# A change to a kernel

A Trainium2 kernel in Tile. Each change is traced through the code before it is run; then its result is given, and at the end why.

## The inputs

From the reference program:

~~~python
D_MODEL = 1024
BATCH = 1
SEQ = 256
DEPTH = 2
GRID_W = 64
CTX_LEN = 256
EPS = 1e-6
DIFF_HEADS = 6
DIFF_DH = 64
DIFF_QK = DIFF_HEADS * 2 * DIFF_DH
DIFF_V = DIFF_HEADS * 2 * DIFF_DH
FOURIER_GROUPS = 4
FOURIER_GC = 64
FOURIER_W = FOURIER_GROUPS * FOURIER_GC
EVEN_IN = 2 * DIFF_QK + DIFF_V + FOURIER_W
EVEN_MIX = DIFF_V + FOURIER_W
Q_BLOCK = 128
ROPE_BASE = 10000.0
ROPE_PAIRS = DIFF_DH // 4
CHUNK = 128
SGU_GROUPS = 8
SGU_GC = 128
SGU_W = SGU_GROUPS * SGU_GC
ODD_IN = 2 * SGU_W
PEER_HEADS = 8
N_KEYS = 128
N_EXPERTS = N_KEYS * N_KEYS
PEER_TOPK = 16
PEER_DQ = 256
PEER_HALF = PEER_DQ // 2
PEER_BLOCK = 128
N_EVEN = (DEPTH + 1) // 2
N_ODD = DEPTH // 2
kernel_name = 'hybrid_diffattn_fourier_sgu_peer_dit'
_drawn_inputs = setup_inputs
def setup_inputs(seed: int = 0) -> dict:
    key = jax.random.key(seed)
    ks = jax.random.split(key, 24)
    D = D_MODEL
    def nrm(k, shape, s):
        return jax.random.normal(k, shape, jnp.float32) * s
    return {
        'x': nrm(ks[0], (BATCH, SEQ, D), 1.0),
        'c': nrm(ks[1], (BATCH, D), 1.0),
        'ctx': nrm(ks[2], (BATCH, CTX_LEN, D), 1.0),
        'c_ctx': nrm(ks[3], (D,), 1.0),
        'ada_w': nrm(ks[4], (DEPTH, D, 6 * D), 0.5 * D ** -0.5),
        'ada_b': nrm(ks[5], (DEPTH, 6 * D), 0.02),
        'norm1_g': 1.0 + nrm(ks[6], (DEPTH, D), 0.02),
        'norm2_g': 1.0 + nrm(ks[7], (DEPTH, D), 0.02),
        'final_g': 1.0 + nrm(ks[8], (D,), 0.02),
        'even_w_in': nrm(ks[9], (N_EVEN, D, EVEN_IN), D ** -0.5),
        'even_w_out': nrm(ks[10], (N_EVEN, EVEN_MIX, D), EVEN_MIX ** -0.5),
        'diff_lambda': nrm(ks[11], (N_EVEN, 4, DIFF_DH), 0.1),
        'diff_norm_g': 1.0 + nrm(ks[12], (N_EVEN, 2 * DIFF_DH), 0.02),
        'odd_w_in': nrm(ks[13], (N_ODD, D, ODD_IN), D ** -0.5),
        'odd_b_in': nrm(ks[14], (N_ODD, ODD_IN), 0.02),
        'sgu_norm_g': 1.0 + nrm(ks[15], (N_ODD, SGU_W), 0.02),
        'sgu_w': nrm(ks[16], (N_ODD, SGU_GROUPS, CHUNK, CHUNK), 0.5 * CHUNK ** -0.5),
        'sgu_b': 1.0 + nrm(ks[17], (N_ODD, SGU_GROUPS, CHUNK), 0.02),
        'odd_w_out': nrm(ks[18], (N_ODD, SGU_W, D), SGU_W ** -0.5),
        'peer_wq': nrm(ks[19], (DEPTH, D, PEER_HEADS * PEER_DQ), D ** -0.5),
        'peer_keys': nrm(ks[20], (DEPTH, PEER_HEADS, 2, N_KEYS, PEER_HALF), PEER_HALF ** -0.5),
        'peer_u': nrm(ks[21], (DEPTH, N_EXPERTS, D), D ** -0.5),
        'peer_v': nrm(ks[22], (DEPTH, N_EXPERTS, D), 0.5),
    }
def setup_inputs(seed=0):
    import zlib
    import numpy as np
    out = dict(_drawn_inputs(seed))
    spreads = {}
    factors = {'norm1_g': 4.394,
     'norm2_g': 9.095,
     'final_g': 9.051,
     'diff_norm_g': 6.034,
     'odd_b_in': 7.672,
     'sgu_norm_g': 50.073,
     'sgu_b': 26.782}
    for name, (base, spread) in spreads.items():
        noise = np.random.default_rng([zlib.crc32(name.encode()), seed]).standard_normal(out[name].shape)
        drawn = base * np.exp(spread * noise) if base else spread * noise
        out[name] = jnp.asarray(drawn.astype(out[name].dtype))
    for name, factor in factors.items():
        out[name] = (out[name] * factor).astype(out[name].dtype)
    return out
~~~

## The kernel

This version passes the check below. Parts that the changes do not touch are left out, as marked.

~~~python
import math
from contextlib import ExitStack
import numpy as np
import concourse.bass as bass
import concourse.tile as tile
from concourse import mybir
from concourse._compat import with_exitstack
F32 = mybir.dt.float32
F32R = mybir.dt.float32r
F16 = mybir.dt.float16
I32 = mybir.dt.int32
U32 = mybir.dt.uint32
AF = mybir.ActivationFunctionType
OP = mybir.AluOpType
AX = mybir.AxisListType
PSUM = bass.MemoryType.PSUM
P = 128
D = 1024
KT = 8
T = 256
W = T + 2
LATE = 4
EPS = 1e-6
NEG = -3.0e38
LAM_INIT = 0.8 - 0.6 * math.exp(0.0)
C_NORM = 0
C_ADAB = C_NORM + 5 * 8
C_HEADG = C_ADAB + 2 * 48
C_BU = C_HEADG + 1
C_SGUG = C_BU + 8
C_END = C_SGUG + 8
K_PERM = 0
K_COS = K_PERM + 128
K_SIN = K_COS + 256
K_DFT = K_SIN + 256
K_CH = K_DFT + 1024
K_IOTA = K_CH + 256
K_END = K_IOTA + 128
K_ID = K_END
K_FOLD = K_ID + 128
RAW_BUFS = 4
HL_BUFS = 3
MIX_BUFS = 6
POOL_KT = 5
RT = 4
TB = 8
GSCALE = 16384.0
TAIL = "F0 s0 s1 s2 F1 s3 F2 F3 s4 fc u3 S t4 A n3 b d0 N S d1 v4 c1 u4 t5 c0 w00 v5 w11 w12 u5 n4 w06 w01 w03 n5 w13 S w04 w07 w16 w14 w05 w02 w15 w10 w17".split()
SGU = "V0 S V1 S R E0 E1 V2 S V3 S E2 E3 V4 S V5 S E4 E5 V6 S V7 S E6 E7 r m0 m1 U6 S G6 U7 S G7 N p0 x0 p1 x1 l0 p2 x2 l1 p3 x3 l2 w00 w10 p4 x4 l3 w01 w11 p5 x5 l4 w02 w12 p6 x6 l5 w03 w13 p7 x7 l6 w04 w14 l7 S w05 w15 w06 w16 w07 w17".split()
START = "Lc Lx M0 sc M1 M2 M3 M4 M5 sx ic ix b S M6 S rc nc2 nc1 nc0 rx nc6 nx1 nx2 nc3 M7 nx0 nx3 C0 S nx4 M8 S Dc0 M9 S Dx0 Q000 M10 nx5 S Q010 M11 nc4 M12 Q020 nx7 S nc5 M13 Q030 M14 nc7 M15 nx6 C1 Q100 S Lk Q110 Dx1 Dc1 a Q120 S Q021 Q130 Q121 Q001 S Q101 Q111 a S Q031 a a Q011 V0 Q131 a Q220 S Q200 a a K Q230 Q210 Q221 a S Q201 V1 a S Q231 S Q211 a V2".split()
HEADS = "k sum a turn ks a S score a q a rk a kc blend a qs values rq sc norm a S".split()
ADA_AT = list(range(68, 116, 6)) + list(range(132, 190, 4)) + list(range(190, 256, 2))
class Stream:
# ... lines 54 to 57 left out
        self.raw = {}
# ... lines 59 to 65 left out
        self.held = 1
        self.cur = 0
    def add(self, src, n, kind, pool=0):
        for i in range(n):
            self.specs.append((src[i], kind, pool))
    def load(self):
        while self.loaded < len(self.specs) and self.loaded < self.freed + RAW_BUFS:
            t = self.raw_pool.tile([P, 1024], F32, name="raw")
            self.nc.sync.dma_start(t, self.specs[self.loaded][0])
            self.raw[self.loaded] = t
            self.loaded += 1
    def _free(self, n):
        self.gone.add(n)
        while self.freed in self.gone:
            self.gone.remove(self.freed)
            self.freed += 1
        self.load()
    def _split(self, n):
        nc = self.nc
        raw = self.raw.pop(n)
        pool = self.hl_pools[self.specs[n][2]]
        hi = pool.tile([P, KT, P], F32R, name="whi")
        lo = pool.tile([P, KT, P], F32R, name="wlo")
# ... lines 89 to 115 left out
    def next(self):
        while callable(self.specs[self.pos][1]):
            self.pos += 1
        n = self.pos
        assert self.specs[n][1] == "split"
        if n not in self.hl:
            self.ahead()
        self.pos += 1
        self.cur = self.specs[n][2]
        return self.hl.pop(n)
    def next_raw(self):
        n = self.pos
        assert self.specs[n][1] == "raw"
        self.load()
        self.pos += 1
        return n, self.raw.pop(n)
@with_exitstack
def trunk(ctx, tc, a, out):
    nc = tc.nc
    ctx.enter_context(tc.manual_schedule())
    stat = ctx.enter_context(tc.tile_pool(name="stat", bufs=1))
    raws = ctx.enter_context(tc.tile_pool(name="raws", bufs=RAW_BUFS))
    hls = ctx.enter_context(tc.tile_pool(name="hls", bufs=HL_BUFS))
    ps = ctx.enter_context(tc.tile_pool(name="ps", bufs=2, space=PSUM))
    V, A_, G = nc.vector, nc.scalar, nc.gpsimd
    def mmb():
        return ps.tile([P, 512], F32, name="mm", bufs=2)
    def gb():
        return ps.tile([P, 512], F32, name="gg", bufs=2)
    def accb():
        return ps.tile([P, 512], F32, name="acc", bufs=4)
    S = Stream(nc, raws, hls)
# ... lines 148 to 160 left out
    def peer_specs(l):
        for i in range(2):
            S.add(a[f"wq{l}"][8 * i:8 * i + 8], 8, "split")
        for j, n in enumerate(("eu", "ev")):
            for i in range(128):
                S.add(a[f"{n}{l}"][i:i + 1], 1, "split")
                if l == 0 and i + 128 * j in ADA_AT:
                    S.add(a["ada1t"][ADA_AT.index(i + 128 * j):], 1, lambda u: ada.pair(u))
# ... lines 169 to 174 left out
    cT = stat.tile([P, KT, 2], F32, name="cT")
    A_.dma_start(cT, a["cT"])
    cols = stat.tile([P, C_END], F32, name="cols")
    x = stat.tile([P, KT, T], F32, name="x")
    ident = stat.tile([P, P], F32, name="ident")
    ones = stat.tile([P, 1], F32, name="ones")
    rep = stat.tile([P, P, RT], F16, name="rep")
    V.memset(ones, 1.0)
    mhalf = stat.tile([P, 2], F32, name="mhalf")
    V.memset(mhalf, -0.5)
    blocks = stat.tile([P, 96], F32, name="blocks")
    mod = stat.tile([P, 2, 48], F32, name="mod")
    sc1 = stat.tile([P, 8], F32, name="sc1")
    thi = stat.tile([P, KT, W], F32R, name="thi")
    tlo = stat.tile([P, KT, W], F32R, name="tlo")
    def ncol(i, n=1):
        return cols[:, i:i + n]
    cs = stat.tile([P, KT, 2], F32, name="cs")
    A_.activation(cs, cT, AF.Silu)
    def lin(p, unit, xhi, xlo, order=range(KT), first=True, last=True, n=T, passes=(0, 1, 2)):
        (whi, wlo), o = unit, p[:, :n]
        terms = (whi, xhi), (whi, xlo), (wlo, xhi)
        for j, k in enumerate(order):
            for i in passes:
                w, t = terms[i]
                nc.tensor.matmul(o, lhsT=w[:, k, :], rhs=t[:, k, :n], start=first and j == 0 and i == passes[0],
                                 stop=last and j == len(order) - 1 and i == passes[-1])
    def wide_part(o, part, act, kk, start, stop):
        (whi, wlo), (th, tl), k = part, act, kk % 4
        wh = whi[:, 2 * k:2 * k + 2, :].rearrange("p a c -> p (a c)")
        wl = wlo[:, 2 * k:2 * k + 2, :].rearrange("p a c -> p (a c)")
        nc.tensor.matmul(o, lhsT=th[:, kk, :], rhs=wh, start=start, stop=False, skip_group_check=True)
        nc.tensor.matmul(o, lhsT=th[:, kk, :], rhs=wl, start=False, stop=False, skip_group_check=True)
        nc.tensor.matmul(o, lhsT=tl[:, kk, :], rhs=wh, start=False, stop=stop, skip_group_check=True)
    def wide(outs, acts):
        for half in range(2):
            u = S.next()
            S.ahead()
            for k in range(4 * half, 4 * half + 4):
                for i, o in enumerate(outs):
                    wide_part(o, u, acts[i], k, k == 0 and i % 2 == 0, k == KT - 1 and i % 2 == 1)
    def sums(p, sq, first, last):
        for tt in range(2):
            nc.tensor.matmul(p[:, tt:tt + 1], lhsT=sq[:, tt * P:(tt + 1) * P], rhs=ones,
                             start=first and tt == 0, stop=last and tt == 1, skip_group_check=True)
    def inv_rms(pool, p, width):
        m = pool.tile([P, 4], F32, name="ir")
        V.tensor_scalar(m[:, 0:2], p[:, 0:2], 1.0 / width, EPS, op0=OP.mult, op1=OP.add)
        G.tensor_tensor(m[:, 2:4], m[:, 0:2], mhalf, op=OP.pow)
        return m[:, 2:4]
    def spread(r, bank=gb):
        p = bank()
        for tt in range(2):
            nc.tensor.matmul(p[:, tt * P:(tt + 1) * P], lhsT=r[:, tt:tt + 1].to_broadcast([P, P]), rhs=ident,
                             start=True, stop=True)
        return p[:, :T]
    class Norm:
        def __init__(self, pool, scale, shift, lag):
            self.pool, self.scale, self.shift, self.low, self.lag = pool, scale, shift, [], lag
            self.acc = pool.tile([P, T], F32, name="acc", bufs=1)
            both = shift[:, :, None].to_broadcast([P, KT, W - T])
            A_.activation(thi[:, :, T:], both, AF.Copy)
            V.tensor_tensor(tlo[:, :, T:], both, thi[:, :, T:].bitcast(F32), op=OP.subtract)
        def feed(self, k):
            sc = self.scale[:, k:k + 1]
            A_.activation(thi[:, k, :T], x[:, k, :], AF.Identity, scale=sc)
            self.low += [k]
            if len(self.low) > self.lag:
                self.lows(1)
            if not self.lag:
                self.square(k)
        def square(self, k):
            if k == 0:
                A_.activation(self.acc, x[:, k, :], AF.Square)
            else:
                sq = self.pool.tile([P, T], F32, name="sq", bufs=2)
                A_.activation(sq, x[:, k, :], AF.Square)
                (V if self.lag else G).tensor_tensor(self.acc, self.acc, sq, op=OP.add)
        def lows(self, n):
            for k in self.low[:n]:
                V.scalar_tensor_tensor(tlo[:, k, :T], x[:, k, :], self.scale[:, k:k + 1],
                                       thi[:, k, :T].bitcast(F32), op0=OP.mult, op1=OP.subtract)
            self.low = self.low[n:]
# ... lines 258 to 300 left out
        def total(self):
            p = gb()
            sums(p, self.acc, True, True)
            self.i = inv_rms(self.pool, p, D)
        def factor(self):
            self.r = self.pool.tile([P, T], F32, name="r", bufs=1)
            A_.activation(self.r, spread(self.i), AF.Copy)
        def scaled(self, k):
            t = self.pool.tile([P, T], F32, name="nt", bufs=6)
            V.scalar_tensor_tensor(t, x[:, k, :], self.scale[:, k:k + 1], self.r, op0=OP.mult, op1=OP.mult)
            return t
        def evict(self, p, i, evict):
            q = self.pool.tile([P, T + 1], F32, name="q")
            V.tensor_tensor(q[:, :T], p[i][:, :T], self.r, op=OP.mult)
            V.tensor_copy(q[:, T:], p[i][:, T:T + 1])
            evict(i, q[:, :T], q[:, T:])
    class LastNorm:
        def __init__(self, pool, g):
            self.pool, self.g, self.p = pool, g, gb()
            self.acc = [pool.tile([P, T], F32, name=f"acc{i}", bufs=1) for i in range(2)]
            self.o = pool.tile([P, KT, T], F32, name="fo", bufs=1)
            self.late = None
        def feed(self, k):
# ... lines 324 to 328 left out
            sq = self.pool.tile([P, T], F32, name="sq", bufs=4)
# ... lines 330 to 339 left out
        def end(self):
            p = spread(inv_rms(self.pool, self.p, D))
            r = self.pool.tile([P, T], F32, name="r", bufs=1)
            A_.activation(r, p, AF.Copy)
            for k in range(2):
                G.tensor_tensor(self.o[:, k, :], self.o[:, k, :], r, op=OP.mult)
            for k in (2, 3, 4, 5, 6, 7):
                V.scalar_tensor_tensor(self.o[:, k, :], x[:, k, :], self.g[:, k:k + 1], p, op0=OP.mult, op1=OP.mult)
                if k == 3:
                    self.store(2)
                    self.store(0)
                elif k % 2:
                    self.store(k - 1)
        def store(self, k):
            nc.sync.dma_start(out[:, k:k + 2, :], self.o[:, k:k + 2, :])
    class Ada:
        def __init__(self):
            self.n, self.done = 0, 0
        def folding(self, t):
            self.fold = t
            nc.sync.dma_start(t, a["consts"][:, K_FOLD:])
# ... lines 361 to 374 left out
        def pair(self, u):
            for j in range(2):
                self.add(u[:, 512 * j:512 * j + 512])
        def cols(self):
            o, n = 16 + 4 * self.done, 4 * (self.n // KT - self.done)
            r = blocks[:, :4 * n].rearrange("p (c b) -> p c b", b=4)
            p = gb()
            for b in range(4):
                nc.tensor.matmul(p[:, :n], lhsT=self.fold[:, 96 - 32 * b:224 - 32 * b], rhs=r[:, :, b],
                                 start=b == 0, stop=b == 3)
            V.tensor_tensor(mod.rearrange("p l c -> p (l c)")[:, o:o + n], p[:, :n], ncol(C_ADAB + o, n), op=OP.add)
            self.done = self.n // KT
    ada = Ada()
    class AdaLoads:
        def __init__(self, pool, bufs, lag, src):
            self.pool, self.bufs, self.lag, self.src = pool, bufs, lag, src
            self.tiles, self.loaded = {}, 0
            self.load(bufs)
        def load(self, upto):
            while self.loaded < min(upto, self.src.shape[0]):
                t = self.pool.tile([P, 512], F32, name="ada", bufs=self.bufs)
                nc.sync.dma_start(t, self.src[self.loaded])
                self.tiles[self.loaded] = t
                self.loaded += 1
        def step(self, n):
            for _ in range(n):
                if ada.n < self.src.shape[0]:
                    ada.add(self.tiles.pop(ada.n))
                    self.load(ada.n + self.bufs - self.lag)
    def mod_scale(o, sc, g):
        V.scalar_tensor_tensor(o, sc, 1.0, g, op0=OP.add, op1=OP.mult)
    def split_to(hi, lo, src):
        A_.activation(hi, src, AF.Copy)
        V.tensor_tensor(lo, src, hi.bitcast(F32), op=OP.subtract)
    def residual(nrm, d, p, gate):
        V.scalar_tensor_tensor(x[:, d, :], p, gate, x[:, d, :], op0=OP.mult, op1=OP.add)
        nrm.feed(d)
    with ExitStack() as mx:
        hst = ExitStack()
        hp = hst.enter_context(tc.tile_pool(name="m0h", bufs=1, side="right"))
        chi = hp.tile([P, KT, T], F32R, name="chi")
        clo = hp.tile([P, KT, T], F32R, name="clo")
        big = mx.enter_context(tc.tile_pool(name="m0", bufs=1))
        cst = big.tile([P, K_END], F32, name="cst")
        vt = big.tile([P, 4, 768], F32, name="vt")
        ft = big.tile([P, 2, 256], F32, name="ft")
        mhi = big.tile([P, KT, T], F32R, name="mhi")
        mlo = big.tile([P, KT, T], F32R, name="mlo")
        lamb = big.tile([P, 256], F32, name="lamb")
        ob = big.tile([P, 6, T], F32, name="ob")
        hg = big.tile([P, 1], F32, name="hg")
        with tc.tile_pool(name="m0n", bufs=2) as npl:
            xc = npl.tile([P, KT, T], F32, name="xc", bufs=1)
            A_.dma_start(cols, a["cols"])
            S.load()
            A_.dma_start(ident, a["consts"][:, K_ID:K_FOLD])
            sh = npl.tile([P, KT, 2], F32, name="sh", bufs=1)
            sc = npl.tile([P, KT, 2], F32, name="sc", bufs=1)
            b2 = npl.tile([P, 16, 2], F32, name="b2", bufs=1)
            xn = npl.tile([P, KT, T], F32, name="xn", bufs=1)
            csr = npl.tile([P, KT, 4], F32R, name="csr", bufs=1)
            A_.activation(csr[:, :, 0:2], cs, AF.Copy)
            V.tensor_tensor(csr[:, :, 2:4], cs, csr[:, :, 0:2].bitcast(F32), op=OP.subtract)
            rows = {}
            def modulation(n):
# ... lines 440 to 442 left out
                if c < 2:
                    m, u = S.next_raw()
                    u = u.rearrange("p (k c) -> p k c", k=2)
                    for k in range(2):
                        nc.tensor.matmul(rows[c][0:2, :], lhsT=cs[:, 2 * q + k, :], rhs=u[:, k, :],
                                         start=q == 0 and k == 0, stop=q == 3 and k == 1)
                    S._free(m)
                    return
                u = S.next()
                for k in range(2):
                    for j in range(2):
                        rhs = u[j].rearrange("p a b -> p (a b)")[:, k * 512:k * 512 + 512]
                        nc.tensor.matmul(rows[c][0:4, :], lhsT=csr[:, 2 * q + k, :], rhs=rhs,
                                         start=q == 0 and k == 0 and j == 0, stop=q == 3 and k == 1 and j == 1)
            def columns(half):
                w = 2 + 2 * half
                ar = npl.tile([4, 1024], F32, name="ar", bufs=1)
                A_.activation(ar[:w, 0:512], rows[2 * half][0:w, :], AF.Copy)
                A_.activation(ar[:w, 512:1024], rows[2 * half + 1][0:w, :], AF.Copy)
                p = gb()
                for n in range(8):
                    nc.tensor.transpose(p[:, w * n:w * n + w], ar[:w, n * P:(n + 1) * P], ident[0:w, 0:w])
                pv = p[:, :8 * w].rearrange("p (s c m) -> p s c m", s=2, m=w)
                k = slice(4 * half, 4 * half + 4)
                bias = b2.rearrange("p (s c) m -> p s c m", s=2)[:, :, k]
                for i, o in enumerate((sh, sc)):
                    V.tensor_tensor(o[:, k], pv[:, i, :, 0:2], bias[:, i], op=OP.add)
                    if half:
# ... lines 471 to 474 left out
            def square_sums(src):
                sq = npl.tile([P, KT, T], F32, name="sq")
                A_.activation(sq, src, AF.Square)
                for n in (4, 2, 1):
                    V.tensor_tensor(sq[:, :n, :], sq[:, :n, :], sq[:, n:2 * n, :], op=OP.add)
                return sq[:, 0, :]
            def inv(sq):
                p = gb()
                sums(p, sq, True, True)
                return inv_rms(npl, p, D)
            def rstd(r):
                t = npl.tile([P, T], F32, name="rstd")
                A_.activation(t, spread(r), AF.Copy)
                return t
            def normalize(eng, j, k):
                dst, src, r = ((xn, x, st.get("x")), (xc, xc, st.get("c")))[j]
                eng.tensor_tensor(dst[:, k, :], src[:, k, :], r, op=OP.mult)
            def modulate(half, js):
                late = []
                for j, src, hi, lo in (((0, xn, thi, tlo), (1, xc, chi, clo))[js],):
                    for k in range(4 * half, 4 * half + 4):
                        h = npl.tile([P, T], F32, name="h", bufs=4)
                        V.tensor_scalar(h, src[:, k, :], sc[:, k, j:j + 1], sh[:, k, j:j + 1],
                                        op0=OP.mult, op1=OP.add)
                        A_.activation(hi[:, k, :T], h, AF.Copy)
                        late.append((G if k % 2 else V, lo[:, k, :T], h, hi[:, k, :T].bitcast(F32)))
                        if len(late) > 2:
# ... lines 502 to 505 left out
            acts = ([(chi[:, :, i * P:(i + 1) * P], clo[:, :, i * P:(i + 1) * P]) for i in range(2)]
                    + [(thi[:, :, i * P:(i + 1) * P], tlo[:, :, i * P:(i + 1) * P]) for i in range(2)])
            def unit():
                u = S.next()
                S.ahead()
                return u
            def banked(banks):
                return [banks[i // 2][:, (i % 2) * 256:(i % 2) * 256 + 256] for i in range(len(acts))]
            def values_out(c, outs):
                for i in range(4):
                    A_.activation(vt[:, i, c * 256:(c + 1) * 256], outs[i], AF.Copy)
            def quarter(outs, part, i, half):
                for k in range(4 * half, 4 * half + 4):
                    wide_part(outs[i], part, acts[i], k, k == 0 and i % 2 == 0, k == KT - 1 and i % 2 == 1)
            S.pool_kt = 3
            st, done, outs, parts, left = {}, set(), {}, {}, {}
            for s in START:
                c, n = s[0], s[1:]
                if c == "L":
                    if n == "c": nc.sync.dma_start(xc, a["ctxT"])
                    if n == "x": nc.sync.dma_start(x, a["xT"])
                    if n == "k":
                        A_.dma_start(cst, a["consts"][:, :K_END])
                        A_.dma_start(lamb, a["lam"].to_broadcast([P, 256]))
                        ada.acc = lambda: big.tile([P, 512], F32, name="acca", bufs=1)
                        ada.turned = lambda: big.tile([P, 512], F32, name="turned", bufs=1)
                        ada.folding(big.tile([P, 224], F32, name="fold"))
# ... lines 533 to 586 left out
        tmp = mx.enter_context(tc.tile_pool(name="m0t", bufs=2))
        V.tensor_copy(rep, cst[:, K_IOTA:K_IOTA + P][:, :, None].to_broadcast([P, P, RT]))
        lw = big.tile([P, 4], F32, name="lw")
        lt = big.tile([P, 64], F32, name="lt")
# ... lines 591 to 599 left out
        def rope_a(src_ps):
            s = tmp.tile([P, T], F32, name="rs")
            A_.activation(s, src_ps, AF.Copy)
            c = tmp.tile([P, T], F32, name="rc")
            G.tensor_tensor(c, s, cst[:, K_COS:K_COS + T], op=OP.mult)
            return s, c
        def rope_b(sc, dst):
            s, c = sc
            p = gb()
            nc.tensor.matmul(p[:, :T], lhsT=cst[:, K_PERM:K_PERM + P], rhs=s, start=True, stop=True)
            m = tmp.tile([P, T], F32, name="rm")
            V.tensor_tensor(m, p[:, :T], cst[:, K_SIN:K_SIN + T], op=OP.mult)
            V.tensor_tensor(dst, m, c, op=OP.add)
        qk, ea, av, hs, hr = {}, {}, {}, {}, {}
        def scores_parts(h):
            qh, kh = qk.pop(h)
            pp = []
            z = tmp.tile([P, 20], F32, name="z")
            for i in range(4):
                m, qt = i // 2, i % 2
                p = accb()
                nc.tensor.matmul(p, lhsT=qh[m * 64:(m + 1) * 64, qt * P:(qt + 1) * P],
                                 rhs=kh[m * 64:(m + 1) * 64, :], start=True, stop=True)
                V.tensor_reduce(z[:, i:i + 1], p, axis=AX.X, op=OP.max)
                pp.append(p)
                yield
            V.tensor_scalar(z[:, 4:8], z[:, 0:4], -0.125, None, op0=OP.mult)
            E = []
            for i in range(4):
                e = tmp.tile([P, 512], F32, name="e", bufs=4)
# ... lines 630 to 632 left out
        def scores(h):
            for _ in scores_parts(h):
                pass
        def blend(h):
            z, E = ea.pop(h)
            V.reciprocal(z[:, 12:16], z[:, 8:12])
            V.tensor_scalar(z[:, 16:18], z[:, 14:16], nlam, None, op0=OP.mult)
            ea[h] = []
            for qt in range(2):
                e2 = tmp.tile([P, 512], F32, name="e2", bufs=1)
                V.tensor_scalar(e2, E[2 + qt], z[:, 16 + qt:17 + qt], None, op0=OP.mult)
                aa = tmp.tile([P, 512], F32, name="aa", bufs=2)
                V.scalar_tensor_tensor(aa, E[qt], z[:, 12 + qt:13 + qt], e2, op0=OP.mult, op1=OP.add)
                ea[h].append(aa)
        def turn(h):
            aT = tmp.tile([P, 4, T], F32, name="aT", bufs=1)
            for qt, aa in enumerate(ea.pop(h)):
                p = accb()
                for k in range(4):
                    nc.tensor.transpose(p[:, k * P:(k + 1) * P], aa[:, k * P:(k + 1) * P], ident)
                A_.activation(aT[:, :, qt * P:(qt + 1) * P], p.rearrange("p (k q) -> p k q", k=4), AF.Copy)
            av[h] = aT
        def values(h):
            aT = av.pop(h)
            p = accb()
            for k in range(4):
                nc.tensor.matmul(p[:, :T], lhsT=vt[:, k, h * P:(h + 1) * P], rhs=aT[:, k, :],
                                 start=k == 0, stop=k == 3)
            sq = tmp.tile([P, T], F32, name="osq")
            A_.activation(sq, p[:, :T], AF.Square)
            A_.activation(ob[:, h, :], p[:, :T], AF.Copy)
            hs[h] = sq
        def head_sum(h):
            pn = accb()
            sums(pn, hs.pop(h), True, True)
            hr[h] = inv_rms(tmp, pn, P)
        def head_norm(h):
            r = spread(hr.pop(h), accb)
            o2 = tmp.tile([P, T], F32, name="oo2")
            V.scalar_tensor_tensor(o2, ob[:, h, :], hg, r, op0=OP.mult, op1=OP.mult)
            split_to(mhi[:, h, :], mlo[:, h, :], o2)
        qs, kb = {}, {}
        def step(h, s):
            if s == "k":
                kb[h] = (mmb(), S.next())
                lin(kb[h][0][:, T:], kb[h][1], thi, tlo)
            elif s == "kc":
                lin(kb[h][0][:, 0:T], kb[h][1], chi, clo)
# ... lines 681 to 684 left out
            elif s == "sc":
                A_.activation(kh(h)[:, 0:T], kb[h][0][:, 0:T], AF.Copy)
            elif s == "q":
                p = mmb()
                lin(p[:, :T], S.next(), thi, tlo)
                qs[h] = p
            elif s == "qs":
                qs[h] = rope_a(qs[h][:, :T])
            elif s == "rq":
# ... lines 694 to 700 left out
                qf = tmp.tile([P, T], F32, name="qh")
# ... lines 702 to 731 left out
        def kh(h):
            if h not in khs:
                khs[h] = tmp.tile([P, 2 * T], F32, name="kh")
            return khs[h]
# ... lines 736 to 741 left out
        def fourier_in(half, i):
            if half not in part:
                part[half] = S.next()
            for k in range(4 * half, 4 * half + 4):
                wide_part(bank[:, i * 256:i * 256 + 256], part[half], acts[2 + i], k, k == 0 and i == 0,
                          k == KT - 1 and i == 1)
        def tail_step(s):
# ... lines 749 to 781 left out
            elif c == "f":
                assert {"F0", "F1", "F2", "F3"} <= have
                A_.activation(ft.rearrange("p t c -> p (t c)"), bank, AF.Copy)
                have.add("fc")
            elif c == "d":
                assert "fc" in have
                p = mmb()
                for tt in range(2):
                    nc.tensor.matmul(p, lhsT=ft[:, tt, n * P:(n + 1) * P],
                                     rhs=cst[:, K_DFT + tt * 512:K_DFT + tt * 512 + 512],
                                     start=tt == 0, stop=tt == 1)
                fx[n] = tmp.tile([P, 512], F32, name="fx")
                A_.activation(fx[n], p, AF.Copy)
            elif c == "c":
                p2 = mmb()
                for j in range(2):
                    nc.tensor.matmul(p2[:, :T], lhsT=cst[:, K_CH + j * P:K_CH + (j + 1) * P],
                                     rhs=fx[n][:, j * T:(j + 1) * T], start=j == 0, stop=j == 1)
                y = tmp.tile([P, T], F32, name="fy")
                A_.activation(y, p2[:, :T], AF.Copy)
                split_to(mhi[:, 6 + n, :], mlo[:, 6 + n, :], y)
                have.add("m%d" % (6 + n))
            elif c == "A":
                ada.cols()
                mod_scale(sc1, mod[:, 0, 32:40], ncol(C_NORM + 16, 8))
                ada.acc = ada.turned = mmb
            elif c == "N":
                assert {"F2", "F3", "A"} <= have
                hst.close()
                nrm = Norm(ln.enter_context(tc.tile_pool(name="ln", bufs=2, side="right")), sc1, mod[:, 0, 24:32], 0)
            elif c == "w":
# ... lines 813 to 819 left out
                wdone[d] += 1
                lin(*first[d], mhi, mlo, (k,), first=start, last=wdone[d] == 8)
                if wdone[d] == 8:
                    S.held = 1
# ... lines 824 to 829 left out
        S.held = 1
        for d in range(8):
            if d < 2:
                p, u = first[d]
            else:
# ... lines 835 to 837 left out
                lin(p, u, mhi, mlo)
            residual(nrm, d, p[:, :T], mod[:, 0, 16 + d:17 + d])
    def peer(layer, nrm, ln, last):
        with ExitStack() as px:
            lx = ExitStack()
            sm = lx.enter_context(tc.tile_pool(name="sm", bufs=1))
            i1T = sm.tile([P, T], F16, name="i1T")
            i2T = sm.tile([P, T], F16, name="i2T")
            gT = [sm.tile([P, T], F16, name=f"gT{i}") for i in range(2)]
            A = [lx.enter_context(tc.tile_pool(name="A0", bufs=1)).tile([P, 64, T], F32, name="A0"), None]
            rt = ExitStack()
            rp = rt.enter_context(tc.tile_pool(name="rp", bufs=1))
            sc = rp.tile([P, 2, 16, P], F32, name="sc")
            S.pool_kt = 0
            with tc.tile_pool(name="rq", bufs=2) as rq:
                for half in range(2):
                    qp = rq.tile([P, 8, T], F32, name="qp", bufs=1)
                    ku = rq.tile([P, 8, P], F32, name="ku", bufs=1)
                    A_.dma_start(ku.rearrange("p l k -> p (l k)"), a[f"keys{layer}"][half])
                    if half == 0:
                        late = nrm.products(LATE, lambda l, q, c: A_.activation(qp[:, l, :], q, AF.Identity, bias=c))
                    for l in range(0 if half else LATE, 8):
                        p = mmb()
                        u = S.next()
                        S.ahead()
                        lin(p, u, thi, tlo)
                        if half == 0 and l == LATE:
                            late()
                            ln.close()
                        A_.activation(qp[:, l, :], p[:, :T], AF.Copy)
                    for tt in range(2):
                        for g in range(2):
                            p = accb()
                            for j in range(4):
                                nc.tensor.matmul(p[:, j * P:(j + 1) * P],
                                                 lhsT=qp[:, g * 4 + j, tt * P:(tt + 1) * P],
                                                 rhs=ku[:, g * 4 + j, :], start=True, stop=True)
                            l0 = half * 8 + g * 4
                            A_.activation(sc[:, tt, l0:l0 + 4, :],
                                          p.rearrange("p (l k) -> p l k", l=4), AF.Copy)
                    S.ahead()
            def routing():
                Vv_ = rp.tile([P, 2, 16, 16], F32, name="V")
                I = rp.tile([P, 2, 16, 16], U32, name="I")
                If = rp.tile([P, 2, 16, 16], F32, name="If")
                cand = rp.tile([P, 8, 112], F32, name="cand")
                CV = rp.tile([P, 2, 8, 16], F32, name="CV")
                CI = rp.tile([P, 8, 16], U32, name="CI")
                ab = [rp.tile([P, 8, 16], I32, name=f"ab{i}") for i in range(4)]
                af = [rp.tile([P, 8, 16], F32, name=f"af{i}") for i in range(4)]
                sel = rp.tile([P, 8, 16], F32, name="sel")
                i16 = rp.tile([P, 16], F32, name="i16")
                V.tensor_copy(i16, rep[:, :16, 0])
                oh = rp.tile([P, 4, 16, 16], F32, name="oh")
                pick = [rp.tile([P, 2, 8, 16], F32, name=f"pick{i}") for i in range(2)]
                gt = rp.tile([P, 2, 8, 16], F32, name="gt")
                gs = rp.tile([P, 2, 8], F32, name="gs")
                gi = rp.tile([P, 2, 8], F32, name="gi")
                yield
                for tt in range(2):
                    for l in range(16):
                        s = sc[:, tt, l, :]
                        v, i = Vv_[:, tt, l], I[:, tt, l]
                        s2 = rp.tile([P, P], F32, name="s2", bufs=2)
# ... lines 902 to 905 left out
                        V.max_index(i[:, 8:16], v[:, 8:16], s2)
                        yield
                    V.tensor_copy(If[:, tt], I[:, tt])
                    Vv = Vv_[:, tt].rearrange("p (h s) k -> p h s k", s=2)
                    Iv = If[:, tt].rearrange("p (h s) k -> p h s k", s=2)
                    for lo_, n, nb in ((0, 4, 16), (4, 12, 4)):
                        o = cand[:, :, 0:64] if lo_ == 0 else cand[:, :, 64:112]
                        V.tensor_tensor(
                            o.rearrange("p h (a b) -> p h a b", b=nb),
                            Vv[:, :, 0, lo_:lo_ + n][:, :, :, None].to_broadcast([P, 8, n, nb]),
                            Vv[:, :, 1, 0:nb][:, :, None, :].to_broadcast([P, 8, n, nb]), op=OP.add)
                        yield
                    for h in range(8):
                        s = cand[:, h, :]
                        s2 = rp.tile([P, P], F32, name="s2", bufs=2)
# ... lines 921 to 924 left out
                        V.max_index(CI[:, h, 8:16], CV[:, tt, h, 8:16], s2[:, :112])
                        yield
                    ci = CI.bitcast(I32)
                    V.tensor_scalar(ab[0], ci, 4, None, op0=OP.logical_shift_right)
# ... lines 929 to 931 left out
                    V.tensor_scalar(sel, ci, 63.5, None, op0=OP.is_gt)
                    yield
                    V.scalar_tensor_tensor(af[2], ab[2], -12.0, ab[0], op0=OP.add, op1=OP.subtract)
                    V.tensor_tensor(af[2], af[2], sel, op=OP.mult)
# ... lines 936 to 938 left out
                    V.tensor_tensor(af[1], ab[1], af[3], op=OP.add)
                    yield
                    for s in range(2):
                        for hh in range(0, 8, 4):
                            sh = [P, 4, 16, 16]
                            V.tensor_tensor(oh, af[s][:, hh:hh + 4, :, None].to_broadcast(sh),
                                            i16[:, None, None, :].to_broadcast(sh), op=OP.is_equal)
                            yield
                            V.tensor_tensor(oh, oh, Iv[:, hh:hh + 4, s, :][:, :, None, :].to_broadcast(sh),
                                            op=OP.mult)
                            yield
                            V.tensor_reduce(pick[s][:, tt, hh:hh + 4], oh, axis=AX.X, op=OP.add)
                            yield
                V.tensor_tensor(gt, CV, CV[:, :, :, 0:1].to_broadcast([P, 2, 8, 16]), op=OP.subtract)
                A_.activation(gt, gt, AF.Exp)
                yield
                V.tensor_reduce(gs, gt, axis=AX.X, op=OP.add)
                V.reciprocal(gi, gs)
                V.scalar_tensor_tensor(gt.rearrange("p t h k -> p (t h) k"),
                                       gt.rearrange("p t h k -> p (t h) k"), GSCALE,
                                       gi.rearrange("p t h -> p (t h)")[:, :, None].to_broadcast([P, 16, 16]),
                                       op0=OP.mult, op1=OP.mult)
                yield
                yield
                for tt in range(2):
                    p = gb()
                    for j, src in enumerate((pick[0], pick[1], gt)):
                        nc.tensor.transpose(p[:, j * P:(j + 1) * P],
                                            src[:, tt].rearrange("p h k -> p (h k)"), ident)
                    for j, dst in enumerate((i1T, i2T, gT[0])):
                        A_.activation(dst[:, tt * P:(tt + 1) * P], p[:, j * P:(j + 1) * P], AF.Copy)
                    V.tensor_tensor(gT[1][:, tt * P:(tt + 1) * P], p[:, 2 * P:3 * P],
                                    gT[0][:, tt * P:(tt + 1) * P], op=OP.subtract)
                    yield
            def gphase(hf):
                todo = None
                for t0 in range(0, T, TB):
                    if todo:
                        mult_in(hf, *todo)
                    o2 = wsp.tile([P, P, TB], F16, name="o2")
                    o1 = wsp.tile([P, 64, TB], F16, name="o1", bufs=1)
                    for o, n, at, idx in ((o2, P, 0, i2T), (o1, 64, hf * 64, i1T)):
                        sh = [P, n, TB // RT, RT]
                        V.tensor_tensor(o.rearrange("p e (a b) -> p e a b", b=RT),
                                        rep[:, at:at + n, None, :].to_broadcast(sh),
                                        idx[:, t0:t0 + TB].rearrange("p (a b) -> p a b", b=RT)[:, None].to_broadcast(sh),
                                        op=OP.is_equal)
                    yield
                    og = [wsp.tile([P, 64, TB], F16, name=f"og{j}") for j in range(2)]
                    for j in range(2):
                        V.tensor_tensor(og[j], o1, gT[j][:, None, t0:t0 + TB].to_broadcast([P, 64, TB]), op=OP.mult)
                    todo = t0, o2, og
                    yield
                mult_in(hf, *todo)
                yield
            def mult_in(hf, t0, o2, og):
                pg = gb()
                pt = pg.rearrange("p (t i) -> p t i", i=64)
                for t in range(TB):
                    for j in range(2):
                        nc.tensor.matmul(pt[:, t, :], lhsT=o2[:, :, t], rhs=og[j][:, :, t], start=j == 0, stop=j == 1)
                av = A[hf][:, :, t0:t0 + TB]
                V.scalar_tensor_tensor(av, pt.rearrange("p t i -> p i t"), 1.0 / GSCALE, av, op0=OP.mult, op1=OP.mult)
            def run(gen, n):
                for _ in range(n):
                    if next(gen, "end") == "end":
                        return True
                return False
            def wsplit(i):
                split_to(thi[:, i % 8, :T], tlo[:, i % 8, :T], A[i // 64][:, i % 64, :])
            units = {}
            def y_mult(d, i):
                o = y[d // 2][:, (d % 2) * T:(d % 2) * T + T]
                w, e = (thi[:, i % 8, :T], tlo[:, i % 8, :T]), units[i]
                for j, (a_, b_) in enumerate(((0, 0), (0, 1), (1, 0))):
                    nc.tensor.matmul(o, lhsT=e[a_][:, d, :], rhs=w[b_], start=i == 0 and d % 2 == 0 and j == 0,
                                     stop=i == 127 and d % 2 == 1 and j == 2, skip_group_check=True)
            r = routing()
            g0 = gphase(0)
            for i in range(128):
                if i == 64:
                    while not run(r, 1):
                        pass
                    rt.close()
                    wsp = px.enter_context(tc.tile_pool(name="wsp", bufs=2, side="right"))
                    A[1] = px.enter_context(tc.tile_pool(name="A1", bufs=1, side="right")).tile([P, 64, T], F32, name="A1")
                p = accb() if i < 120 else mmb()
                u = S.next()
                S.ahead()
                lin(p[:, :T], u, thi, tlo)
                if i == 127:
                    while not run(g0, 1):
# ... lines 1031 to 1037 left out
            for i in range(128):
                if i == 61:
                    while not run(g1, 1):
                        pass
                    if layer == 0:
                        f = wsp.tile([P, P, TB], F16, name="o2").rearrange("p a b -> p (a b)").bitcast(F32)
                        ada.folding(f[:, :224])
                if i == 62:
                    lx.close()
                    if layer == 0:
                        S.hl_pools[1] = mixer1.enter_context(tc.tile_pool(name="hlm", bufs=MIX_BUFS))
                units[i] = S.next()
                S.ahead()
                if i < 126:
                    wsplit(i + 2)
                if i < 128 - last:
                    for d in range(8):
                        y_mult(d, i)
                    del units[i]
                if i < 61:
                    run(g1, 1 if i % 12 else 2)
            if layer == 0:
                ada.cols()
            def tail():
                for b in range(4):
                    for d in range(2 * b, 2 * b + 2):
                        for i in range(128 - last, 128):
                            y_mult(d, i)
                    for d in range(2 * b, 2 * b + 2):
                        yield d, y[b][:, (d % 2) * T:(d % 2) * T + T], mod[:, layer, 40 + d:41 + d]
            return tail
    mixer1 = ExitStack()
    tail = peer(0, nrm, ln, 2)
    S.pool_kt = POOL_KT
    with mixer1 as mx:
        big = mx.enter_context(tc.tile_pool(name="m1", bufs=1))
        tmp = mx.enter_context(tc.tile_pool(name="m1t", bufs=2))
        ut = big.tile([P, 8, T], F32, name="ut")
        vv = big.tile([P, 2, 1024], F32, name="vv")
        vn = big.tile([P, 2, 1024], F32, name="vn")
        st1 = big.tile([P, 2, 4], F32, name="st1")
        rv = big.tile([P, 4], F32, name="rv")
        mod_scale(sc1, mod[:, 1, 8:16], ncol(C_NORM + 8, 8))
        nrm = Norm(tmp, sc1, mod[:, 1, 0:8], KT)
        for d, p, g in tail():
            residual(nrm, d, p, g)
        def u_late(d, q, c):
            b = tmp.tile([P, 1], F32, name="ub")
            V.tensor_tensor(b, c, ncol(C_BU + d), op=OP.add)
            A_.activation(ut[:, d, :], q, AF.Gelu_apprx_tanh, bias=b)
        rest = nrm.products(6, u_late)
        bvb = big.tile([P, 1024], F32, name="bvb")
        A_.dma_start(bvb, a["bv"].to_broadcast([P, 1024]))
        bsb = big.tile([P, 8, P], F32, name="bsb")
        A_.dma_start(bsb.rearrange("p g c -> p (g c)"), a["bs"].to_broadcast([P, 1024]))
        wsT = big.tile([P, 8, P], F32, name="wsT")
        A_.dma_start(wsT.rearrange("p g c -> p (g c)"), a["sgu_wT"][0])
        mhi = big.tile([P, KT, T], F32R, name="m1hi")
        mlo = big.tile([P, KT, T], F32R, name="m1lo")
        mod_scale(sc1, mod[:, 1, 32:40], ncol(C_NORM + 24, 8))
        ln = ExitStack()
        have, vb, uu, mm, first, wdone = set(), {}, {}, {}, {}, [0, 0]
        def step1(s):
# ... lines 1101 to 1116 left out
            elif c == "E":
                cc, tt = n // 2, n % 2
                assert "V%d" % (2 * cc + 1) in have
                z = tmp.tile([P, 256], F32, name="z")
                V.tensor_tensor(z, vb[cc][:, tt * 256:tt * 256 + 256], bvb[:, cc * 256:(cc + 1) * 256], op=OP.add)
                vc = vv[:, tt, cc * 256:(cc + 1) * 256]
                A_.activation(vc, z, AF.Gelu_apprx_tanh)
                A_.activation(vn[:, tt, cc * 256:(cc + 1) * 256], vc, AF.Square, accum_out=st1[:, tt, cc:cc + 1])
            elif c == "r":
                assert all("E%d" % i in have for i in range(8))
# ... lines 1127 to 1129 left out
            elif c == "m":
                assert "r" in have
                V.tensor_scalar(vn[:, n, :], vv[:, n, :], rv[:, 2 + n:3 + n], None, op0=OP.mult)
            elif c == "U":
                assert "V7" in have and (n == 6 or "U6" in have)
                uu[n] = mmb()
                lin(uu[n], S.next(), thi, tlo)
            elif c == "G":
                A_.activation(ut[:, n, :], uu[n][:, :T], AF.Gelu_apprx_tanh, bias=ncol(C_BU + n))
            elif c == "N":
                assert "U7" in have
                nrm = Norm(ln.enter_context(tc.tile_pool(name="ln", bufs=2, side="right")), sc1, mod[:, 1, 24:32], 0)
            elif c == "p":
                assert {"m0", "m1"} <= have
                p = accb()
                for i in range(2):
                    nc.tensor.matmul(p[:, i * P:(i + 1) * P], lhsT=vn[:, i, n * P:(n + 1) * P], rhs=wsT[:, n, :],
                                     start=True, stop=True)
                mm[n] = p
            elif c == "x":
                assert "R" in have and (n < 6 or "G%d" % n in have)
                s_ = tmp.tile([P, 2, P], F32, name="s")
# ... lines 1152 to 1154 left out
                q = tmp.tile([P, T], F32, name="m", bufs=3)
                G.tensor_tensor(q, s_.rearrange("p n c -> p (n c)"), ut[:, n, :], op=OP.mult)
                A_.activation(mhi[:, n, :], q, AF.Copy)
                mm[n] = q
                assert n < 3 or "l%d" % (n - 3) in have
# ... lines 1160 to 1162 left out
            elif c == "w":
# ... lines 1164 to 1170 left out
                wdone[d] += 1
                lin(*first[d], mhi, mlo, (k,), first=start, last=wdone[d] == 8)
                if wdone[d] == 8:
                    S.held = 1
            else:
                assert 0, s
            have.add(s)
        for s in SGU:
            step1(s)
        assert "N" in have and wdone == [8, 8]
        S.held = 1
        for d in range(8):
            if d < 2:
                p = first[d][0]
            else:
                p = mmb()
                lin(p, unit(), mhi, mlo)
            residual(nrm, d, p[:, :T], mod[:, 1, 16 + d:17 + d])
    tail = peer(1, nrm, ln, 2)
    with tc.tile_pool(name="fin", bufs=2) as fin:
        nrm = LastNorm(fin, ncol(C_NORM + 32, 8))
        for d, p, g in tail():
            residual(nrm, d, p, g)
        nrm.end()
    assert S.pos == len(S.specs)
def _shape_constants():
    c = np.zeros((P, K_FOLD + 224), np.float32)
    c[:, K_ID:K_ID + P] = np.eye(P)
    c[:, K_FOLD + 96:K_FOLD + 128] = np.tile(np.eye(32), (4, 1))
    perm = np.zeros((P, P))
    for m in range(2):
        for i in range(64):
            q, r = divmod(i, 16)
            s = m * 64 + (q ^ 1) * 16 + r
            perm[s, m * 64 + i] = -1.0 if q % 2 == 0 else 1.0
    c[:, K_PERM:K_PERM + P] = perm
    rows = T // 64
    rr = np.repeat(np.arange(rows, dtype=np.float32), 64)
    cc = np.tile(np.arange(64, dtype=np.float32), rows)
# ... lines 1210 to 1213 left out
    c[:, K_COS:K_COS + T] = np.tile(np.cos(ang).T, (2, 1))
    c[:, K_SIN:K_SIN + T] = np.tile(np.sin(ang).T, (2, 1))
# ... lines 1216 to 1227 left out
def _units(w):
    n = w.shape[1] // P
    return np.ascontiguousarray(w.reshape(KT, P, n, P).transpose(2, 1, 0, 3)).reshape(n, P, 1024)
def _wide(w):
    n = w.shape[1] // 256
    return np.ascontiguousarray(w.reshape(2, 4, P, n, 256).transpose(3, 0, 2, 1, 4)).reshape(2 * n, P, 1024)
def _long(w, c=1024):
    n = w.shape[1] // c
    return np.ascontiguousarray(w.reshape(KT, P, n, c).transpose(2, 0, 1, 3)).reshape(KT * n, P, c)
def _cols(v):
    return np.asarray(v).reshape(-1, P).T
# ... lines 1239 to 1275 left out
def _cols_tokens(t):
    return np.ascontiguousarray(t.reshape(T, KT, P).transpose(2, 1, 0))
def kernel(**inputs):
# ... lines 1279 to 1283 left out
    for n, v in arrays.items():
        aps[n] = nc.dram_tensor(f"in_{n}", v.shape, mybir.dt.from_np(v.dtype), kind="ExternalInput").ap()
    out = nc.dram_tensor("out_0_dram", (P, KT, T), F32, kind="ExternalOutput").ap()
# ... lines 1287 to 1292 left out
~~~

## The check

Each version is built for the chip and then run in the instruction-level simulator with its race detector on. The run must end, and the outputs must be finite and agree with the reference within bounds. A version can fail by a data race, a semaphore race, a deadlock, NaN or inf, wrong values, a read of memory that it has not written, or a refusal by the build. The simulator fills memory that was never written with NaN and refuses most reads of bytes that still belong to an earlier tile. Tile gives a tile its slot at its first write; tiles of one tag take their slots in the order in which the code first writes them, while other ready work may be reordered; a deadlock over slots is found when the kernel is built.

## Change 1, to the kernel above

~~~diff
--- before.py
+++ after.py
@@ -993,12 +993,12 @@
                 yield
             def mult_in(hf, t0, o2, og):
                 pg = gb()
-                pt = pg.rearrange("p (t i) -> p t i", i=64)
+                pt = pg.rearrange("p (i t) -> p i t", t=TB)
                 for t in range(TB):
                     for j in range(2):
-                        nc.tensor.matmul(pt[:, t, :], lhsT=o2[:, :, t], rhs=og[j][:, :, t], start=j == 0, stop=j == 1)
+                        nc.tensor.matmul(pt[:, :, t], lhsT=o2[:, :, t], rhs=og[j][:, :, t], start=j == 0, stop=j == 1)
                 av = A[hf][:, :, t0:t0 + TB]
-                V.scalar_tensor_tensor(av, pt.rearrange("p t i -> p i t"), 1.0 / GSCALE, av, op0=OP.mult, op1=OP.mult)
+                V.scalar_tensor_tensor(av, pt, 1.0 / GSCALE, av, op0=OP.mult, op1=OP.mult)
             def run(gen, n):
                 for _ in range(n):
                     if next(gen, "end") == "end":
@@ -1007,12 +1007,15 @@
             def wsplit(i):
                 split_to(thi[:, i % 8, :T], tlo[:, i % 8, :T], A[i // 64][:, i % 64, :])
             units = {}
-            def y_mult(d, i):
-                o = y[d // 2][:, (d % 2) * T:(d % 2) * T + T]
-                w, e = (thi[:, i % 8, :T], tlo[:, i % 8, :T]), units[i]
-                for j, (a_, b_) in enumerate(((0, 0), (0, 1), (1, 0))):
-                    nc.tensor.matmul(o, lhsT=e[a_][:, d, :], rhs=w[b_], start=i == 0 and d % 2 == 0 and j == 0,
-                                     stop=i == 127 and d % 2 == 1 and j == 2, skip_group_check=True)
+            def y_mult(i, halves=range(2)):
+                w = thi[:, i % 8, :T], tlo[:, i % 8, :T]
+                e = [u.rearrange("p k c -> p (k c)") for u in units[i]]
+                for n, (a_, b_) in enumerate(((0, 0), (1, 0), (0, 1))):
+                    for tt in range(2):
+                        for h in halves:
+                            nc.tensor.matmul(y[2 * h + tt], lhsT=w[a_][:, tt * P:tt * P + P],
+                                             rhs=e[b_][:, 512 * h:512 * h + 512],
+                                             start=i == 0 and n == 0, stop=i == 127 and n == 2)
             r = routing()
             g0 = gphase(0)
             for i in range(128):
@@ -1051,20 +1054,25 @@
                 if i < 126:
                     wsplit(i + 2)
                 if i < 128 - last:
-                    for d in range(8):
-                        y_mult(d, i)
+                    y_mult(i)
                     del units[i]
                 if i < 61:
                     run(g1, 1 if i % 12 else 2)
             if layer == 0:
                 ada.cols()
             def tail():
-                for b in range(4):
-                    for d in range(2 * b, 2 * b + 2):
-                        for i in range(128 - last, 128):
-                            y_mult(d, i)
-                    for d in range(2 * b, 2 * b + 2):
-                        yield d, y[b][:, (d % 2) * T:(d % 2) * T + T], mod[:, layer, 40 + d:41 + d]
+                ys = [raws.tile([P, 1024], F32, name="raw").rearrange("p (t c) -> p t c", t=2) for _ in range(2)]
+                for h in range(2):
+                    for i in range(128 - last, 128):
+                        y_mult(i, (h,))
+                    A_.activation(ys[h][:, 0], y[2 * h], AF.Copy)
+                    V.tensor_copy(ys[h][:, 1], y[2 * h + 1])
+                for h in range(2):
+                    for d in range(4 * h, 4 * h + 4):
+                        p = gb()
+                        for tt in range(2):
+                            nc.tensor.transpose(p[:, tt * P:tt * P + P], ys[h][:, tt, d % 4 * P:d % 4 * P + P], ident)
+                        yield d, p[:, :T], mod[:, layer, 40 + d:41 + d]
             return tail
     mixer1 = ExitStack()
     tail = peer(0, nrm, ln, 2)
~~~

### Trace

1. The diff, hunk by hunk.
- Hunk 1, `mult_in`: the view `pt` of the `gg` PSUM bank goes from `p t i` to `p i t` with `t=TB`. Each matmul writes `pt[:, :, t]`, 64 columns at step 8. The VectorE read uses `pt` directly.
- Hunk 2, `y_mult`: the operands swap. `thi`/`tlo` slices [128,128] become `lhsT`, and the weight unit [128,512] becomes `rhs`. The output is a whole bank `y[2*h+tt]`. The flags are new and `skip_group_check` is dropped.
- Hunk 3: the main loop calls `y_mult(i)` once.
- Hunk 4, `tail`: two new tiles of tag `raw` in pool `raws` (4 slots), two evacuation copies for each half, and fp32 transposes into `gg` banks that are yielded to `residual`.

2. Hunk 1, addresses. `pg` is [128,512] fp32, and `(i t)` with t=8 gives i=64. Token t=0 writes columns 0, 8, …, 504. Token t=3 writes 3, 11, …, 507. Token t=7 writes 7, …, 511. The sets are disjoint, cover the bank and stay inside it. `rhs=og[j][:, :, t]` has 64 elements, matching 64 output columns. The Trainium skill, page "PSUM — Partial Sum Buffer", treats strided matmul output as slower and says it sets bits only on the columns it addresses, so the form is legal.

3. Hunk 1, flags. Does the start of token t spoil another token? `start=j == 0` clears the written-bits of the whole bank but not the data. For t=0, j=0 overwrites and sets its bits, and j=1 adds. For t=1, j=0 clears every bit. Token 0's group is complete by then and is never added to again. The same page states that matmuls start and complete in program order, so no two groups are open at once. Element `pt[p, i, t]` meets `av[p, i, t]` of shape [128,64,8], which is the pairing the old `p t i -> p i t` view gave. The values are unchanged.

4. Hunk 2, algebra. Let hi and lo be index 0 and 1. The old code computed `e[a_][:, d, :].T @ w[b_]`, contracting over the 128 partitions, giving [feature of block d, token]. The new code computes `w[a_][:, tt*P:...].T @ e[b_][:, 512h:512h+512]`, giving [token of block tt, column (k c)]. Column k·128+c with k in 4h..4h+3 is feature c of block d=k. The terms (0,0), (1,0), (0,1) are whi·ehi, wlo·ehi and whi·elo, the same three as before. Both operands are F32R in SBUF with N=512, one bank. `lhsT` is a 128-column F32R slice of a `thi` row, with element-aligned offsets 0 and 128.

5. Hunk 2, flags and banks. The allocation of `y` is left out. The old indexing `y[d // 2][:, (d % 2) * T: ... + T]` shows four tiles with at least 512 columns, and a bank holds 512. At i=0, n=0 the loop writes y0, y2 (tt=0) and y1, y3 (tt=1), each with start, each in its own bank, so no start clears another group. At i=60 all 12 matmuls accumulate. With `last`=2 the main loop ends at i=125. In `tail`, h=0 runs i=126 and 127 on y0 and y1, and h=1 does so on y2 and y3. Each bank gets its stop at i=127, n=2, its last write. Every bank has one start, one stop and one output region, so the group is well formed without `skip_group_check`. `units[126]` and `units[127]` are not deleted, since `del` sits under `i < 128 - last`.

6. Hunk 4, data path. `ys[h]` is [128, 2, 512]. ScalarE writes `ys[h][:, 0]` from `y[2h]` and VectorE writes `ys[h][:, 1]` from `y[2h+1]`. These are different banks, while TensorE goes on to the other two. Both halves of each tile are written before any transpose. `d % 4 * P` is (d%4)·128: d=0 gives 0, d=5 gives 128 in h=1, which is column 640, block 5, and d=7 gives 384:512. The transpose yields [feature, token] in columns tt·128, matching `x[:, d, :]`. The two transposes write disjoint columns and nothing accumulates.

7. Hunk 4, `raw` slots. Can `ys` get a slot? `load` allows `self.loaded < self.freed + RAW_BUFS`, so up to four loads are issued whose readers come later in the code. In layer 1 the specs end with the last `ev` unit. No loads are outstanding at the second `tail`, and the slots are free there. In layer 0 mixer weights follow, as `nrm.products(6, u_late)` and the `U` steps consume units. Each `_free` issues the next load, so four loads are outstanding at the end of `peer(0)`. Their splits are traced at later `S.next()`/`S.ahead()` calls, after `tail`. The copies into `ys[0]` are the fifth first write of the tag and wait for the release of the oldest load n, which needs `_split(n)`. `ys[1]` likewise needs `_split(n+1)`.

8. Is that a cycle? `trunk` enters `tc.manual_schedule()`. If each engine keeps traced order, the ScalarE copy into `ys[0]` stands before any later ScalarE work of the split. The engines of `_split` and the spec list are left out. In the data alone, the splits write `whi`/`wlo` in a pool chosen by the spec. `hlm`, opened at i=62 with 6 slots, holds 3 hi/lo pairs if the tags are shared, or 6 if separate. `ahead` may already have filled it, in which case the slots free only through matmuls on `thi`, which `Norm.feed` writes after `residual`, which reads `p`, which reads `ys`. Under traced order, or with `hlm` full, the release of load n depends on work behind the `ys` copies. The printed `load` bound puts four unread tiles in four slots before them.

9. Hunk 4, `gg` slots (2). In layer 0, `Norm.__init__` takes no bank, and the p tiles alternate, each released by its `residual`. In layer 1, `LastNorm.__init__` calls `gb()` for `self.p`, which takes a slot at its first write inside `feed` (left out) and holds it until `end`. The p tiles then run through the single remaining slot: p(d+1) waits for `residual` d, which waits only for p(d). Both slots can be needed at once only as p(d) and `self.p`, which fits. In `end`, `inv_rms` reads `self.p` before `spread` writes a new bank. This serialises and does not block.

10. Weighing. Hunks 1 to 3 preserve the values, and no space is added. The one open fault is step 7 and 8: at the first `tail`, two extra `raw` tiles are written while the stream's lookahead holds all four slots with loads that are read only later in the code. The build would meet this before any simulation. The doubt is how far ready splits may move ahead of the copies under the manual schedule and how many `hlm` slots are free. The forecast is a slot deadlock found at build.

Verdict before the run: it deadlocks (chance of passing: 36 in 100).

### Result

The version deadlocked.

~~~text
DeadlockException: Deadlock detected!
Tile raw_12052 (needed by I-12066, InstActivation from kernel.py::1068) is waiting for a slot of tag 'raw' (without tag= or offset=, a tile's tag is its name) of pool 'raws' (bufs=4); all of that tag's slots are held by raw_11981, raw_12001, raw_12021, raw_12027.
If the tiles on a line above must be live at the same time, raise bufs= for their tag or give some of them another tag.
  line 1295, in kernel: with tile.TileContext(nc) as tc:
~~~

## Trying a fix

Steps 7 and 8 found it: raw_12052 is a `ys` tile, I-12066 its ScalarE copy, and the four named holders fill the `RAW_BUFS` slots. `ys` needs 8 KiB per partition outside the stream's tag; a right-side pool, closed after the last yield, supplies it.

~~~diff
--- before.py
+++ after.py
@@ -1062,5 +1062,7 @@
                 ada.cols()
             def tail():
-                ys = [raws.tile([P, 1024], F32, name="raw").rearrange("p (t c) -> p t c", t=2) for _ in range(2)]
+                yx = ExitStack()
+                yp = yx.enter_context(tc.tile_pool(name="ysp", bufs=2, side="right"))
+                ys = [yp.tile([P, 2, 512], F32, name="ys") for _ in range(2)]
                 for h in range(2):
                     for i in range(128 - last, 128):
@@ -1074,4 +1076,5 @@
                             nc.tensor.transpose(p[:, tt * P:tt * P + P], ys[h][:, tt, d % 4 * P:d % 4 * P + P], ident)
                         yield d, p[:, :T], mod[:, layer, 40 + d:41 + d]
+                yx.close()
             return tail
     mixer1 = ExitStack()
~~~

The copies no longer wait for stream loads; `wsp` and `A1` on that side are already closed, and their last uses precede the copies. The new risk is 8 KiB beside `hlm`, `m1` and `m1t`. The right-side `ln` pool, opened later beside the same pools, likely needs at least as much, so the space should exist. Hunks 1 to 3 have not yet been simulated. Chance of passing: 80 in 100.

The patched version passed the check.

The run confirms that the patched version builds and agrees with the reference within bounds, though it was not run on a chip. The patch cures the fault: no `ys` tile takes a stream slot, and all four hunks stay. It costs 8 KiB per partition while `tail` runs. The one `tail` serves both layers, so no other place needs mending. No run tested a hunk alone.

## Why change 1 failed

The rule is the message's: tiles of one tag that are live together must fit in `bufs`. In the printed lines of the passing kernel only `load` takes the tag `raw`, and its bound `self.loaded < self.freed + RAW_BUFS` equals the pool's `bufs`, so the loader could not outrun its slots. Tiles that it does not count break that balance.

On a chip. The build stops while the instructions are being ordered, so no program exists and nothing reaches a chip.

The trace in hindsight. Step 7 decided it, and holds. Step 8 rested on left-out lines (`_split` in part, `ahead`, the spec list) and on a guess about `tc.manual_schedule()`. One of its alternatives falls: by the message a tile's tag is its name, and `whi` and `wlo` differ, so six pairs fit in `hlm`; whether all six were taken is not printed. The message settles only the outcome that step 10 left in doubt, since all four slots were still held when the copy needed one; it does not say whether traced order or `hlm` slots blocked the split. Steps 5 and 9 rested on the unprinted `y` allocation and `LastNorm.feed`. The patched version keeps the new `mult_in`, `y_mult`, transposes and `gb()` use and passes, which bears out the results of steps 2 to 6 and 9 in the simulator. Step 7's claim that layer 1 has free `raw` slots was not tested.

To carry over. When a change borrows tiles under a tag that a prefetching loader already uses, count the tiles the loader holds unread at that point and add the new ones against `bufs`. If those that must be live together exceed `bufs`, and the loader's readers are traced after the new tiles' first writes and cannot run ahead of them, expect a slot deadlock at build.
